# A change to a kernel

A Trainium2 kernel in raw Bass. Each change is traced through the code before it is run; then its result is given, and at the end why.

## The inputs

From the reference program:

~~~python
D_MODEL = 1024
BATCH = 1
SEQ = 512
DEPTH = 1
CTX_LEN = 256
GRID_W = 64
N_MOD = 6
POOL_WINDOWS = (2, 4, 8, 16)
N_POOL_GROUPS = len(POOL_WINDOWS)
POOL_GROUP_DIM = D_MODEL // 8
D_POOL = N_POOL_GROUPS * POOL_GROUP_DIM
HEAD_DIM = 64
N_HEADS = D_MODEL // HEAD_DIM
D_RWKV = N_HEADS * HEAD_DIM
N_DIR = 2
LORA_W = 64
LORA_A = 64
LORA_G = 128
SHORT_CONV = 3
D_CONV = 3 * D_RWKV + N_DIR * LORA_W + N_DIR * LORA_A + LORA_G
N_BRANCHES = 2
D_IN = D_POOL + D_CONV + N_BRANCHES * D_MODEL
GN_EPS = 64e-5
RMS_EPS = 1e-6
DECAY_OFFSET = 0.5
N_GROUPS = 4
EXPERTS_PER_GROUP = 8
N_EXPERTS = N_GROUPS * EXPERTS_PER_GROUP
TOP_K = 2
D_EXPERT = D_MODEL // 4
kernel_name = 'hybrid_pool_rwkv7_hmoe_dit'
_drawn_inputs = setup_inputs
def setup_inputs(seed: int = 0) -> dict:
    key = jax.random.key(seed)
    ks = iter(jax.random.split(key, 40))
    L = DEPTH
    def nrm(shape, scale):
        return jax.random.normal(next(ks), shape, jnp.float32) * scale
    conv_base = jnp.array([0.25, 0.5, 0.25], jnp.float32)[None, :, None]
    return {
        'x': nrm((BATCH, SEQ, D_MODEL), 1.0),
        'c': nrm((BATCH, D_MODEL), 1.0),
        'ctx': nrm((BATCH, CTX_LEN, D_MODEL), 1.0),
        'c_ctx': nrm((D_MODEL,), 1.0),
        'ada_w': nrm((L, D_MODEL, N_MOD * D_MODEL), 0.5 * D_MODEL ** -0.5),
        'ada_b': nrm((L, N_MOD * D_MODEL), 0.02),
        'norm_gains': 1.0 + nrm((L, 4, D_MODEL), 0.05),
        'w_in': nrm((L, D_MODEL, D_IN), D_MODEL ** -0.5),
        'conv_w': conv_base + nrm((L, SHORT_CONV, D_CONV), 0.05),
        'pool_w': nrm((L, N_POOL_GROUPS, POOL_GROUP_DIM, POOL_GROUP_DIM), POOL_GROUP_DIM ** -0.5),
        'pool_scale': 1.0 + nrm((L, D_POOL), 0.05),
        'pool_proj': nrm((L, D_POOL, D_MODEL), D_POOL ** -0.5),
        'w0': jax.random.uniform(next(ks), (L, N_DIR, D_RWKV), jnp.float32, -6.0, 0.0),
        'w2': nrm((L, N_DIR, LORA_W, D_RWKV), 0.1),
        'a0': nrm((L, N_DIR, D_RWKV), 0.5),
        'a2': nrm((L, N_DIR, LORA_A, D_RWKV), 0.1),
        'g2': nrm((L, LORA_G, D_RWKV), LORA_G ** -0.5),
        'k_k': 0.85 + nrm((L, D_RWKV), 0.05),
        'k_a': 1.0 + nrm((L, D_RWKV), 0.05),
        'r_k': nrm((L, N_HEADS, HEAD_DIM), 0.1),
        'lnx_w': 1.0 + nrm((L, D_RWKV), 0.05),
        'lnx_b': nrm((L, D_RWKV), 0.02),
        'rwkv_proj': nrm((L, D_RWKV, D_MODEL), D_RWKV ** -0.5),
        'w_out': nrm((L, D_MODEL, D_MODEL), D_MODEL ** -0.5),
        'router_group_w': nrm((L, D_MODEL, N_GROUPS), D_MODEL ** -0.5),
        'router_group_b': nrm((L, N_GROUPS), 0.01),
        'router_expert_w': nrm((L, D_MODEL, N_EXPERTS), D_MODEL ** -0.5),
        'router_expert_b': nrm((L, N_EXPERTS), 0.01),
        'expert_w_gate': nrm((L, N_EXPERTS, D_MODEL, D_EXPERT), D_MODEL ** -0.5),
        'expert_w_up': nrm((L, N_EXPERTS, D_MODEL, D_EXPERT), D_MODEL ** -0.5),
        'expert_w_down': nrm((L, N_EXPERTS, D_EXPERT, D_MODEL), D_EXPERT ** -0.5),
    }
def setup_inputs(seed=0):
    import zlib
    import numpy as np
    out = dict(_drawn_inputs(seed))
    spreads = {}
    factors = {'lnx_b': 3.52}
    for name, (base, spread) in spreads.items():
        noise = np.random.default_rng([zlib.crc32(name.encode()), seed]).standard_normal(out[name].shape)
        drawn = base * np.exp(spread * noise) if base else spread * noise
        out[name] = __import__('jax').numpy.asarray(drawn.astype(out[name].dtype))
    for name, factor in factors.items():
        out[name] = (out[name] * factor).astype(out[name].dtype)
    return out
~~~

## The kernel

This version passes the check below. Parts that the changes do not touch are left out, as marked.

~~~python
from contextlib import ExitStack
import concourse.bass as bass
import numpy as np
from concourse import mybir
F32 = mybir.dt.float32
U32 = mybir.dt.uint32
I32 = mybir.dt.int32
ALU = mybir.AluOpType
ACT = mybir.ActivationFunctionType
AX = mybir.AxisListType
ds = bass.ds
P = 128
D = 1024
KT = D // P
SEQ, CTX = 512, 256
TOK = CTX + SEQ
HD = 64
C = 64
CTX_CHUNKS, LAT_CHUNKS = CTX // C, SEQ // C
# ... lines 20 to 46 left out
def pool_table():
    rows = SEQ // GRID_W
# ... lines 49 to 56 left out
    out = [np.kron(mean(rows, w), mean(GRID_W, w)) - np.eye(SEQ) for w in WINDOWS]
    return np.ascontiguousarray(np.stack(out).reshape(4, SEQ // P, P, SEQ).transpose(0, 2, 1, 3).astype(np.float32))
# ... lines 59 to 74 left out
def modulation(nc, g, I):
    with ExitStack() as ctx:
        sb = lambda n, s, d=F32: ctx.enter_context(nc.sbuf_tensor(n, s, d))
        sem = lambda n: ctx.enter_context(nc.semaphore(n))
# ... lines 79 to 84 left out
        bias = sb("ada_bias", [1, 6 * D])
# ... lines 86 to 88 left out
        ps = [ctx.enter_context(nc.psum_tensor(f"mod_ps{k}", [P, 512], F32)) for k in range(4)]
        pt = [ctx.enter_context(nc.psum_tensor(f"mod_pt{k}", [P, 4, P], F32)) for k in range(4)]
# ... lines 91 to 94 left out
        with nc.Block() as block:
            @block.sync
            def _(sp):
                sp.dma_start(cvec[:, :, :], I["cvecs"]).then_inc(small, 16)
                sp.dma_start(bias[:, :], I["ada_b"]).then_inc(small, 16)
# ... lines 100 to 113 left out
            def _(act):
                act.wait_ge(small, 64)
                act.activation(sig[:, :, :], cvec[:, :, :], ACT.Sigmoid).then_inc(silu_ready, 1)
                for n in range(NF):
                    act.wait_ge(first_done, n + 1)
                    act.activation(first[:, n * 512:n * 512 + 512], ps[n % 2][:, :], ACT.Copy).then_inc(first_read, 1)
                for n in range(NR):
                    act.wait_ge(rest_done, n + 1)
                    act.activation(rest[:, n, :], ps[2 + n % 2][:, :], ACT.Copy).then_inc(rest_read, 1)
# ... lines 123 to 146 left out
            def _(pe):
                pe.wait_ge(small, 64)
                pe.wait_ge(lhs_ready, 1)
                for n in range(NF):
# ... lines 151 to 155 left out
                    pe.matmul(ps[n % 2][:, :], ones[:, :], bias[:, n * 512:n * 512 + 512], start=False, stop=True).then_inc(first_done, 1)
# ... lines 157 to 162 left out
                for n in range(NR):
# ... lines 164 to 167 left out
                    pe.matmul(ps[2 + n % 2][:, :], ones[:, :], bias[:, (NF + n) * 512:(NF + n + 1) * 512], start=False, stop=True).then_inc(rest_done, 1)
def norm_and_turn(nc, g, I):
    with ExitStack() as ctx:
        sb = lambda n, s, d=F32: ctx.enter_context(nc.sbuf_tensor(n, s, d))
        sem = lambda n: ctx.enter_context(nc.semaphore(n))
# ... lines 173 to 175 left out
        sq = sb("x_sq", [P, D])
        st = sb("x_stat", [P, 4, NT])
        tmp = sb("x_tmp", [P, KT, P])
        pt = [ctx.enter_context(nc.psum_tensor(f"x_pt{k}", [P, KT, P], F32)) for k in range(2)]
# ... lines 180 to 182 left out
        with nc.Block() as block:
            @block.sync
            def _(sp):
                for t in range(NT):
                    src = I["ctx"][t * P:t * P + P, :] if t < CTX // P else I["x"][(t - 2) * P:(t - 1) * P, :]
                    sp.dma_start(xs[:, t, :], src).then_inc(loaded[t], 16)
            @block.scalar
            def _(act):
                for t in range(NT):
                    act.wait_ge(loaded[t], 16)
                    act.activation(sq[:, :], xs[:, t, :], ACT.Square, accum_out=st[:, 0, t:t + 1])
# ... lines 194 to 197 left out
            def _(dve):
# ... lines 199 to 203 left out
                for t in range(NT + 1):
# ... lines 205 to 208 left out
                    if t >= 1:
                        s = t - 1
                        which = 1 if s < CTX // P else 0
                        scale = g["mod"][:, KT:2 * KT, which:which + 1].to_broadcast([P, KT, P])
                        shift = g["mod"][:, 0:KT, which:which + 1].to_broadcast([P, KT, P])
                        dve.wait_ge(turned, s + 1)
                        dve.tensor_tensor(tmp[:, :, :], pt[s % 2][:, :, :], scale, ALU.mult).then_inc(evac, 1)
                        dve.drain()
                        dve.tensor_tensor(g["hT"][:, :, s * P:s * P + P], tmp[:, :, :], shift, ALU.add)
# ... lines 218 to 227 left out
def low_rank_inputs(nc, g, I):
    with ExitStack() as ctx:
        sb = lambda n, s, d=F32: ctx.enter_context(nc.sbuf_tensor(n, s, d))
        sem = lambda n: ctx.enter_context(nc.semaphore(n))
        w = sb("lr_w", [P, 3, KT, P])
        y = sb("lr_y", [P, 3, TOK])
        ps = [[ctx.enter_context(nc.psum_tensor(f"lr_ps{j}{k}", [P, 512], F32)) for k in range(2)] for j in range(3)]
        wl, mm, cv = sem("lr_loaded"), sem("lr_mm"), sem("lr_conv")
        hT, xw, xa, xg, chan = g["hT"], g["xw"], g["xa"], g["xg"], g["chan"]
        with nc.Block() as block:
# ... lines 238 to 241 left out
            def _(pe):
                pe.wait_ge(wl, 16)
                for j in range(3):
                    for part, (a, n) in enumerate(((CTX, SEQ), (0, CTX))):
                        if j == 2 and part == 1:
                            continue
                        for k in range(KT):
                            last = pe.matmul(ps[j][part][:, 0:n], w[:, j, k, :], hT[:, k, a:a + n], start=(k == 0), stop=(k == KT - 1))
                    last.then_inc(mm, 1)
            @block.vector
            def _(dve):
# ... lines 253 to 255 left out
                for j in range(3):
                    dve.wait_ge(mm, j + 1)
                    tap = lambda q: chan[:, 16 + 3 * j + q:17 + 3 * j + q]
                    for part, (a, n) in enumerate(((CTX, SEQ), (0, CTX))):
# ... lines 260 to 273 left out
            def _(act):
# ... lines 275 to 279 left out
                act.activation(xg[:, :], y[:, 2, CTX:TOK], ACT.Sigmoid)
def prepare(nc, g, I):
    with ExitStack() as ctx:
        sb = lambda n, s, d=F32: ctx.enter_context(nc.sbuf_tensor(n, s, d))
        sem = lambda n: ctx.enter_context(nc.semaphore(n))
# ... lines 285 to 296 left out
        rkd = sb("pr_rkd", [P, SEQ])
# ... lines 298 to 300 left out
        bank = [ctx.enter_context(nc.psum_tensor(f"pr_ps{j}", [P, 512], F32)) for j in range(8)]
# ... lines 302 to 308 left out
        hT, heads = g["hT"], g["mask"]("heads")
# ... lines 310 to 313 left out
        lat = slice(CTX, TOK)
        parts = ((CTX, SEQ), (0, CTX))
# ... lines 316 to 319 left out
        with nc.Block() as block:
# ... lines 321 to 357 left out
            def _(pe):
                pe_o.start(pe)
                with pe.Fori(0, KT // 2) as i:
                    for u in range(2):
# ... lines 362 to 364 left out
                        def project(name):
                            j, _y, lat_bank, ctx_bank, _q = mixed[name]
                            for kt in range(KT):
                                last = pe.matmul(lat_bank[:, :], wv[:, j * KT + kt, :], hT[:, kt, lat], start=(kt == 0), stop=(kt == KT - 1))
                            if ctx_bank is not None:
                                for kt in range(KT):
                                    last = pe.matmul(ctx_bank[:, 0:CTX], wv[:, j * KT + kt, :], hT[:, kt, 0:CTX], start=(kt == 0), stop=(kt == KT - 1))
# ... lines 372 to 399 left out
            def _(act):
                act_o.start(act)
                with act.Fori(0, KT // 2) as i:
                    for u in range(2):
# ... lines 404 to 406 left out
                        def tap(name, used):
# ... lines 408 to 412 left out
                            last = act.activation(y[:, lat], b[:, :], ACT.Copy, scale=pr(q + 1))
                            if bc is not None:
                                last = act.activation(y[:, 0:CTX], bc[:, 0:CTX], ACT.Copy, scale=pr(q + 1))
                            act_o.done(f"tap_{name}", last)
                        def sig(name):
# ... lines 418 to 420 left out
                            for part, (a, n) in enumerate(parts):
                                last = act.activation(y[:, d, a:a + n], pair[part][:, 0:n], ACT.Sigmoid, bias=pr(p0))
# ... lines 423 to 433 left out
                        for d in range(2):
# ... lines 435 to 437 left out
                            act.activation(e_in[:, :], cum[:, d, :], ACT.Exp, scale=-DECAY)
                            act.activation(e_out[:, :], cum[:, d, :], ACT.Exp, scale=DECAY)
                            act_o.done(f"exp{d}", act.activation(e_prev[:, :], cumx[:, d, :], ACT.Exp, scale=-DECAY))
                            if d == 0:
                                act.wait_ge(dve_s, dve_o.value("guard", m))
                                act.activation(norm[:, :], norm[:, :], ACT.Ln)
                                act.drain()
                                act_o.done("rnorm", act.activation(rnorm[:, :], norm[:, :], ACT.Exp, scale=-0.5))
# ... lines 446 to 459 left out
            def _(dve):
# ... lines 461 to 468 left out
                dve.tensor_scalar(g["mean_w"], g["mask"]("heads"), 1.0 / HD, None, ALU.mult)
                with dve.Fori(0, KT // 2) as i:
                    for u in range(2):
# ... lines 472 to 477 left out
                        for name in ("k", "r", "v"):
# ... lines 479 to 485 left out
                            todo = [(b, CTX, SEQ)] + ([(bc, 0, CTX)] if bc is not None else [])
# ... lines 487 to 500 left out
                        for d in range(2):
                            f = slice(None, None, 1 if d == 0 else -1)
                            rs = reset[:, d, :, :].rearrange("p c t -> p (c t)")
                            dve.wait_ge(act_s, act_o.value(f"sig_w{d}", m))
                            dve.tensor_tensor_scan(cum[:, d, f], rs[:, f], s_dec[:, d, f], 0.0, ALU.mult, ALU.add)
# ... lines 506 to 528 left out
    sb = lambda nm, s: ctx.enter_context(nc.sbuf_tensor(nm, s, F32))
# ... lines 530 to 537 left out
def recurrence(nc, g, part, S, q):
# ... lines 539 to 542 left out
    with ExitStack() as ctx:
        sb = lambda nm, s, d=F32: ctx.enter_context(nc.sbuf_tensor(f"{nm}_{part}", s, d))
        sem = lambda nm: ctx.enter_context(nc.semaphore(f"{nm}_{part}"))
        KR, KRs, bd, W, Arb, PC, yc = (q[x] for x in ("KR", "KRs", "bd", "W", "Arb", "PC", "yc"))
        inputs = ["B", "Kh", "V"]
        bank = [ctx.enter_context(nc.psum_tensor(f"rc_ps{j}_{part}", [P, H, P], F32)) for j in range(8)]
# ... lines 549 to 558 left out
        before = {x: stages[j - 2] for j, x in enumerate(stages)}
        before.update(SX="G32", Xt="X32", U="Xt", S="U", Y="SX", B="Y" if with_y else "SX", Kh="S")
# ... lines 561 to 571 left out
        with nc.Block() as block:
# ... lines 573 to 618 left out
            def _(pe):
                pe_o.start(pe)
                with pe.Fori(0, n) as i:
# ... lines 622 to 644 left out
                    for stage in ("B", "Kh"):
                        for d, h in dh:
                            if stage == "B" and h == 0:
                                pe.wait_ge(loaded[d], (i + 1) * 16 * (1 + 2 * len(inputs)))
# ... lines 649 to 701 left out
            def _(act):
                act_o.start(act)
                with act.Fori(0, n) as i:
                    for d in range(2):
                        for h in range(2):
                            act.wait_ge(pe_s, pe_o.value(f"B.{h}@{d}", i))
                            act_o.done(f"M.{h}@{d}", act.activation(
                                half(W[d]["M"], h).rearrange("p h (a t) -> p h a t", a=2),
                                ps("B", d, h)[:, :, 0:C].unsqueeze(2).to_broadcast([P, H, 2, C]), ACT.Copy, scale=-1.0))
                    def copy(stage, dst, scale=1.0):
                        for d in range(2):
                            for h in range(2):
                                act.wait_ge(pe_s, pe_o.value(f"{stage}.{h}@{d}", i))
                                act_o.done(f"{stage}.{h}@{d}", act.activation(half(W[d][dst], h), ps(stage, d, h)[:, :, :], ACT.Copy, scale=scale))
# ... lines 716 to 721 left out
                    for d in range(2):
                        for h in range(2):
# ... lines 724 to 726 left out
                            if with_y:
                                act.activation(half(yc[d], h), ps("SX", d, h)[:, :, C:P], ACT.Copy)
                            for hh in range(2):
                                q = slice(64 * hh, 64 * hh + 64)
                                last = act.activation(W[d]["XT"][q, H * h:H * h + H, q], ps("SX", d, h)[q, :, 0:C], ACT.Copy)
# ... lines 732 to 735 left out
            def _(pool):
                if part == 0:
                    for x in inputs:
                        pool.memset(bd[1][x][:, :, :], 0.0)
                    pool.drain().then_inc(cleared, 1)
                pool_o.start(pool)
                with pool.Fori(0, n) as i:
                    for d in range(2):
                        pool.wait_ge(pe_s, pe_o.value(f"SX.1@{d}", i, 1))
                        pool.wait_ge(loaded[d], (i + 1) * 16 * (1 + 2 * len(inputs)))
                        pool.sem_inc(g["noted"]["pool"], 1)
                        pool_o.done(f"KR.{d}", pool.tensor_copy(KRs[d][:, :, :, :], KR[d][:, :, :, :]))
                    for d in range(2):
                        pool.wait_ge(pe_s, pe_o.value(f"U.1@{d}", i, 1))
                        pool.sem_inc(g["noted"]["pool"], 1)
                        pool_o.done(f"I.{d}", pool.tensor_copy(W[d]["Tt"][:, :, :], g["ident"].unsqueeze(1).to_broadcast([P, KT, P])))
            @block.vector
            def _(dve):
                if part == 0:
                    for x in inputs:
                        dve.memset(bd[0][x][:, :, :], 0.0)
                    dve.drain().then_inc(cleared, 1)
                    for d in range(2):
                        dve.memset(W[d]["XT"][:, :, :], 0.0)
                        dve.memset(S[d][:, :, :], 0.0)
                    dve.drain()
                dve_o.start(dve)
                mask = lambda nm: g["mask"](nm).unsqueeze(1).to_broadcast([P, H, P])
                dh = [(d, h) for d in range(2) for h in range(2)]
                with dve.Fori(0, n) as i:
                    dve.drain()
                    for d in range(2):
                        chunk = dve.snap(i + first) if d == 0 else dve.snap(i * -1 + (first + n - 1))
                        dve.tensor_copy(PC[:, d, :], g["decay_end"][:, d, ds(chunk, 1), :].rearrange("p a i -> p (a i)"))
                    def product(stage, d, h):
                        dve.wait_ge(pe_s, pe_o.value(f"{stage}.{h}@{d}", i))
                        return ps(stage, d, h)
                    both = lambda d: g["mask"](("up_both", "low_both")[d])
                    for d, h in dh:
                        src = product("B", d, h)
                        dve.wait_ge(act_s, act_o.value(f"M.{h}@{d}", i))
                        if with_y:
                            dve_o.done(f"B.{h}@{d}", dve.tensor_tensor(half(Arb[d], h), src[:, :, C:P], both(d)[:, C:P].unsqueeze(1).to_broadcast([P, H, C]), ALU.mult))
                        else:
                            dve.sem_inc(dve_s, 1)
                            dve_o.next += 1
                    for d, h in dh:
                        dve.wait_ge(pool_s, pool_o.value(f"I.{d}", i))
                        dve.sem_inc(g["noted"]["dve"], 1)
                        dve_o.done(f"Tt1.{h}@{d}", dve.copy_predicated(half(W[d]["Tt"], h), mask(sets[d][0]).bitcast(U32), half(W[d]["M"], h)))
                    for d, h in dh:
                        src = product("Kh", d, h)
                        dve_o.done(f"Kh.{h}@{d}", dve.tensor_tensor(half(W[d]["Ak"], h), src[:, :, :], both(d).unsqueeze(1).to_broadcast([P, H, P]), ALU.mult))
                    for b in (*LEVELS, 32):
                        for d, h in dh:
                            src = product(f"X{b}", d, h)
                            dve.sem_inc(g["noted"]["dve"], 1)
                            mk = mask(f"{sets[d][1]}{b}" if b < 32 else sets[d][2]).bitcast(U32)
                            dve_o.done(f"X{b}.{h}@{d}", dve.copy_predicated(half(W[d]["T" if b < 32 else "Tt"], h), mk, src[:, :, :]))
                    if with_y:
                        for d, h in dh:
                            src = product("Y", d, h)
                            dve_o.done(f"Y.{h}@{d}", dve.tensor_tensor(half(yc[d], h), half(yc[d], h), src[:, :, 0:C], ALU.add))
                    for d, h in dh:
                        src = product("S", d, h)
                        dve.tensor_tensor(half(S[d], h), half(S[d], h), src[:, :, :], ALU.add)
                        dve.drain()
                        dve_o.done(f"S.{h}@{d}", dve.tensor_tensor(half(S[d], h), half(S[d], h), PC[:, d, H * h:H * h + H].unsqueeze(2).to_broadcast([P, H, P]), ALU.mult))
def pool_buffers(nc, ctx):
    sb = lambda n, s: ctx.enter_context(nc.sbuf_tensor(n, s, F32))
    space = sb("pl_w_box", [P, KT * D])
    return {"w": space[:, 0:KT * 512].rearrange("p (k n) -> p k n", k=KT), "pw": sb("pl_pw", [P, 4, P]), "u": sb("pl_u", [P, SEQ // P, 512]),
            "box": space[:, KT * 512:].rearrange("p (j t n) -> p j t n", j=2, n=SEQ), "w_out": space[:, :].rearrange("p (k n) -> p k n", k=KT),
            "pw_loaded": ctx.enter_context(nc.semaphore("pl_pw_loaded")),
            "loaded": ctx.enter_context(nc.semaphore("pl_loaded")), "boxed": [ctx.enter_context(nc.semaphore(f"pl_box{j}")) for j in range(2)]}
def read_out(nc, g, I, ry, pb):
    with ExitStack() as ctx:
        sb = lambda n, s, d=F32: ctx.enter_context(nc.sbuf_tensor(n, s, d))
        sem = lambda n: ctx.enter_context(nc.semaphore(n))
        g2, b2 = sb("ro_g2", [P, D]), sb("ro_b2", [P, KT])
# ... lines 816 to 826 stand in the diff
        gate, gated = sem("ro_gates"), sem("ro_gated")
        chan = g["chan"]
        N = 2 * KT
        with nc.Block() as block:
            @block.sync
            def _(sp):
                sp.dma_start(pb["w"][:, :, :], I["w_pool"]).then_inc(pb["loaded"], 16)
                sp.dma_start(g2[:, :], I["g2"]).then_inc(loaded, 16)
                for d in range(2):
                    sp.dma_start(y[:, d, :, :, :].rearrange("p c k t -> p c (k t)"),
                                 g["y_chunks"][d:d + 1, :].rearrange("a (c p n) -> (a p) c n", c=LAT_CHUNKS, p=P)).then_inc(y_loaded[d], 16)
                sp.dma_start(pb["pw"][:, :, :], I["pool_w"]).then_inc(pb["pw_loaded"], 16)
                for j in range(2):
                    sp.dma_start(pb["box"][:, j, :, :], I["pool_box"][j]).then_inc(pb["boxed"][j], 16)
            @block.tensor
# ... lines 842 to 851 stand in the diff
                for q in range(8):
                    pool_input(q)
                pe.wait_ge(loaded, 16)
                for j in range(N + 2):
                    if j < N and j % 2 == 1:
                        pool_input(8 + j // 2)
                    if j < N:
                        if j < 2:
                            pe.wait_ge(y_loaded[j], 16)
                        if j >= 2:
                            pe.wait_ge(cen_s, j - 1)
                        pe.matmul(means[j % 2][:, :], g["mean_w"], tile(j % 2, j // 2), start=True, stop=True).then_inc(mean_s, 1)
# ... lines 864 to 882 stand in the diff
                    if j < N:
                        act.wait_ge(cen_s, j + 1)
                        if j >= 2:
                            act.wait_ge(var_s, j - 1)
                        act.activation(by_chunk(sq[:, j % 2, :]), tile(j % 2, j // 2), ACT.Square).then_inc(sq_s, 1)
                    if j >= 2:
# ... lines 889 to 914 stand in the diff
                            dve.drain()
                            dve.tensor_tensor(by_chunk(out), tile(0, k), tile(1, k), ALU.add)
                            dve.drain()
                            dve.tensor_scalar(out, out, chan[:, 25 + k:26 + k], b2[:, k:k + 1], ALU.mult, ALU.add)
                            dve.drain()
# ... lines 920 to 926 stand in the diff
        sb = lambda n, s, d=F32: ctx.enter_context(nc.sbuf_tensor(n, s, d))
        sem = lambda n: ctx.enter_context(nc.semaphore(n))
        pw, u, box, boxed = pb["pw"], pb["u"], pb["box"], pb["boxed"]
        diff = sb("pl_diff", [P, 4, SEQ])
        ps = [ctx.enter_context(nc.psum_tensor(f"pl_ps{k}", [P, SEQ], F32)) for k in range(8)]
        d_ps, d_sb, y_ps = sem("pl_d_ps"), sem("pl_d_sb"), sem("pl_y_ps")
        with nc.Block() as block:
            @block.sync
            def _(sp):
                for j in (2, 3):
                    sp.wait_ge(d_ps, j - 1)
                    sp.dma_start(box[:, j % 2, :, :], I["pool_box"][j]).then_inc(boxed[j % 2], 16)
                next_loads(sp)
            @block.tensor
            def _(pe):
                pe.wait_ge(pb["pw_loaded"], 16)
                def make(j):
                    pe.wait_ge(d_sb, j + 1)
                    pe.matmul(ps[j][:, :], pw[:, j, :], diff[:, j, :], start=True, stop=True).then_inc(y_ps, 1)
                for j in range(4):
                    pe.wait_ge(boxed[j % 2], 16 * (j // 2 + 1))
                    for t in range(NT):
                        last = pe.matmul(ps[4 + j][:, :], u[:, t, j * P:j * P + P], box[:, j % 2, t, :], start=(t == 0), stop=(t == NT - 1))
                    last.then_inc(d_ps, 1)
                    if j:
                        make(j - 1)
                make(3)
            @block.vector
            def _(dve):
                for j in range(4):
                    dve.wait_ge(d_ps, j + 1)
                    dve.tensor_copy(diff[:, j, :], ps[4 + j][:, :]).then_inc(d_sb, 1)
            @block.scalar
            def _(act):
                for j in range(4):
                    act.wait_ge(y_ps, j + 1)
                    act.activation(py[:, j, :], ps[j][:, :], ACT.Copy, scale=g["chan"][:, 41 + j:42 + j])
MG = 2 * KT + 4 + KT
def merge_buffers(nc, ctx):
    return ctx.enter_context(nc.sbuf_tensor("mg_w", [P, 2, MG, P], F32)), [ctx.enter_context(nc.semaphore(f"mg_loaded{u}")) for u in range(2)]
def merge(nc, g, I, py, ry, merged, w, loaded, next_loads):
    with ExitStack() as ctx:
        sb = lambda n, s, d=F32: ctx.enter_context(nc.sbuf_tensor(n, s, d))
        sem = lambda n: ctx.enter_context(nc.semaphore(n))
        sig = sb("mg_sig", [P, 2, 2, SEQ])
        ps = [[ctx.enter_context(nc.psum_tensor(f"mg_ps{u}{k}", [P, SEQ], F32)) for k in range(4)] for u in range(2)]
        pe_s, act_s, dve_s = sem("mg_pe"), sem("mg_act"), sem("mg_dve")
        pe_o = Order(pe_s, ["gp", "gr", "pp", "rp"])
        act_o = Order(act_s, ["gp", "gr"])
        dve_o = Order(dve_s, ["pp", "rp", "out"])
        hT = g["hT"]
        NW = P * MG * P
        with nc.Block() as block:
            @block.sync
            def _(sp):
                next_loads(sp)
                with sp.Fori(0, KT // 2 - 1) as i:
                    for u in range(2):
                        at = sp.snap(i * 2 * NW + (u + 2) * NW)
                        sp.wait_ge(pe_s, i * 8 + 4 * u + 4)
                        sp.dma_start(w[:, u, :, :], flat(I["w_merge"], at, NW).rearrange("(p m n) -> p m n", p=P, m=MG)).then_inc(loaded[u], 16)
            @block.tensor
            def _(pe):
                with pe.Fori(0, KT // 2) as i:
                    for u in range(2):
                        m = i * 2 + u
                        pe.wait_ge(loaded[u], (i + 1) * 16)
                        pe.wait_ge(dve_s, i * 6)
                        for name, w0, n, src in (("gp", 0, KT, None), ("gr", KT, KT, None), ("pp", 2 * KT, 4, py), ("rp", 2 * KT + 4, KT, ry)):
                            for k in range(n):
                                rhs = hT[:, k, CTX:TOK] if src is None else src[:, k, :]
                                last = pe.matmul(ps[u]["gp gr pp rp".split().index(name)][:, :], w[:, u, w0 + k, :], rhs, start=(k == 0), stop=(k == n - 1))
                            pe_o.done(name, last)
            @block.scalar
            def _(act):
                with act.Fori(0, KT // 2) as i:
                    for u in range(2):
                        m = i * 2 + u
                        for k, name in enumerate(("gp", "gr")):
                            act.wait_ge(pe_s, m * 4 + k + 1)
# ... lines 1007 to 1021 left out
def project_out(nc, g, I, merged, x1, logits, w, w_loaded):
    NT = SEQ // P
    with ExitStack() as ctx:
        sb = lambda n, s, d=F32: ctx.enter_context(nc.sbuf_tensor(n, s, d))
        sem = lambda n: ctx.enter_context(nc.semaphore(n))
# ... lines 1027 to 1029 left out
        sq = sb("po_sq", [P, D])
# ... lines 1031 to 1033 left out
        ps = [ctx.enter_context(nc.psum_tensor(f"po_ps{k}", [P, D], F32)) for k in range(2)]
        pt = ctx.enter_context(nc.psum_tensor("po_pt", [P, KT, P], F32))
        pl = ctx.enter_context(nc.psum_tensor("po_pl", [P, NT, P], F32))
# ... lines 1037 to 1042 left out
        with nc.Block() as block:
# ... lines 1044 to 1088 left out
            def _(act):
                for t in range(NT):
                    act.wait_ge(pe_m, t + 1)
                    act.activation(sq[:, :], ps[t % 2][:, :], ACT.Square, accum_out=st[:, t, 0:1])
# ... lines 1093 to 1096 left out
                    act.activation(sq[:, :], x1[:, t, :], ACT.Square, accum_out=st[:, t, 4:5])
# ... lines 1098 to 1103 left out
                    act.activation(fT[:, t % 2, :, :], pt[:, :, :], ACT.Copy).then_inc(act_fT, 1)
# ... lines 1105 to 1139 left out
def route(nc, g, I, logits, R, w, wl):
    NT = SEQ // P
    with ExitStack() as ctx:
        sb = lambda n, s, d=F32: ctx.enter_context(nc.sbuf_tensor(n, s, d))
        sem = lambda n: ctx.enter_context(nc.semaphore(n))
# ... lines 1145 to 1159 left out
        ps = ctx.enter_context(nc.psum_tensor("rt_ps", [P, NT + 1, NE], F32))
        pt = ctx.enter_context(nc.psum_tensor("rt_pt", [P, TILES], F32))
# ... lines 1162 to 1165 left out
        with nc.Block() as block:
# ... lines 1167 to 1193 left out
            def _(act):
                act.wait_ge(ex, 1)
                act.activation(eg[:, :, :], tg[:, :, :], ACT.Exp).then_inc(ex_done, 1)
                act.wait_ge(ex, 2)
                act.activation(e2[:, :, :], mb[:, :, :], ACT.Exp).then_inc(ex_done, 1)
# ... lines 1199 to 1210 left out
            def _(dve):
# ... lines 1212 to 1257 left out
                gate = lambda j: R["gate"][:, j, :].unsqueeze(2)
                tt(gate(0), m1[:, :, :], w1[:, :, :], ALU.mult)
                tt(gate(1), gate(0), e2[:, :, :], ALU.mult)
# ... lines 1261 to 1299 left out
def experts(nc, g, I, R, w, wl):
    with ExitStack() as ctx:
        sb = lambda n, s, d=F32: ctx.enter_context(nc.sbuf_tensor(n, s, d))
        sem = lambda n: ctx.enter_context(nc.semaphore(n))
# ... lines 1304 to 1308 left out
        hT = sb("ex_hT", [P, 2, 2, P])
        y = sb("ex_y", [P, 2, D])
        p_x = ctx.enter_context(nc.psum_tensor("ex_px", [P, KT, P], F32))
        p_gu = [ctx.enter_context(nc.psum_tensor(f"ex_pgu{u}", [P, 2 * FE], F32)) for u in range(2)]
        p_h = [ctx.enter_context(nc.psum_tensor(f"ex_ph{u}", [P, 2, P], F32)) for u in range(2)]
        p_y = ctx.enter_context(nc.psum_tensor("ex_py", [P, D], F32))
# ... lines 1315 to 1317 left out
        steps = ("idx", "turned", "xT", "gu", "sig", "h", "hturned", "hT", "down", "y")
# ... lines 1319 to 1335 left out
        def down(pe, u, v):
            for q in range(2):
                for k in range(2):
                    last = pe.matmul(p_y[:, q * 512:q * 512 + 512], hT[:, v, k, :], dn(u)[:, k, q * 512:q * 512 + 512], start=(k == 0), stop=(k == 1))
            return last
        def copy_xT(act, v):
            return act.activation(xT[:, v, :, :], p_x[:, :, :], ACT.Copy)
        def sigmoid(act, v):
            return act.activation(sg[:, v, :], p_gu[v][:, 0:FE], ACT.Sigmoid)
        def copy_y(act, v):
            return act.activation(y[:, v, :], p_y[:, :], ACT.Copy)
# ... lines 1347 to 1350 left out
        def copy_hT(dve, v):
            return dve.tensor_copy(hT[:, v, :, :], p_h[v][:, :, :])
# ... lines 1353 to 1363 left out
        with nc.Block() as block:
# ... lines 1365 to 1399 left out
            def _(pe):
# ... lines 1401 to 1407 left out
                def make_down(t, u):
                    pe.wait_ge(s["hT"], t + 1)
# ... lines 1410 to 1456 left out
            def _(dve):
# ... lines 1458 to 1460 left out
                def make_hT(t, v):
                    dve.wait_ge(s["hturned"], t + 1)
                    copy_hT(dve, v).then_inc(s["hT"], 1)
# ... lines 1464 to 1479 left out
        with nc.Block() as block:
# ... lines 1481 to 1507 left out
            def _(pe):
                def body(i):
# ... lines 1510 to 1516 left out
                    pe.wait_ge(s["hT"], i + 1)
# ... lines 1518 to 1530 left out
            def _(dve):
                def body(i):
# ... lines 1533 to 1535 left out
                    copy_hT(dve, 0).then_inc(s["hT"], 1)
                spill(dve, body)
def combine(nc, g, I, R, x1, out):
    NT = SEQ // P
    with ExitStack() as ctx:
        sb = lambda n, s, d=F32: ctx.enter_context(nc.sbuf_tensor(n, s, d))
        sem = lambda n: ctx.enter_context(nc.semaphore(n))
# ... lines 1543 to 1545 left out
        sq = sb("cb_sq", [P, D])
# ... lines 1547 to 1549 left out
        with nc.Block() as block:
# ... lines 1551 to 1565 left out
            def _(act):
                for t in range(NT):
                    act.wait_ge(acc_s, t + 1)
                    act.activation(sq[:, :], acc[:, t, :], ACT.Square, accum_out=st[:, t, 0:1])
# ... lines 1570 to 1573 left out
            def _(dve):
                dve.wait_ge(loaded, 32)
                dve.tensor_tensor(gt[:, :], gt[:, :], gain[:, :], ALU.mult)
                for t in range(NT):
                    dve.wait_ge(gath[t], 32)
                    dve.tensor_scalar(rows[:, t, 0, :], rows[:, t, 0, :], R["gate"][:, 0, t:t + 1], None, ALU.mult)
                    dve.drain()
                    dve.scalar_tensor_tensor(out=acc[:, t, :], in0=rows[:, t, 1, :], scalar=R["gate"][:, 1, t:t + 1], in1=rows[:, t, 0, :], op0=ALU.mult, op1=ALU.add).then_inc(acc_s, 1)
# ... lines 1582 to 1590 left out
def layout(a):
# ... lines 1592 to 1619 left out
    out["g2"] = L["g2"]
# ... lines 1621 to 1623 left out
    gates = tiles(win[:, 512 + 3456:])
    pp, rp = (w.reshape(-1, P, KT, P).transpose(2, 1, 0, 3) for w in (L["pool_proj"], L["rwkv_proj"]))
    out["w_merge"] = np.concatenate([gates[0:KT], gates[KT:], pp, rp], 2).reshape(KT, P, MG * P)
# ... lines 1627 to 1634 left out
def program(nc, I, out):
    with ExitStack() as ctx:
        sb = lambda n, s, d=F32: ctx.enter_context(nc.sbuf_tensor(n, s, d))
# ... lines 1638 to 1647 left out
        g["hT"] = sb("hT", [P, KT, TOK])
        g["xg"] = sb("xg_sb", [P, SEQ])
        g["bonus"] = sb("bonus_sb", [P, KT, SEQ])
        g["decay_end"] = sb("decay_end", [P, 2, CHUNKS, KT])
        g["small"] = sb("small_sb", [P, 4])
        g["gn_eps"] = g["small"][:, 0:1]
        mean_w = sb("mean_w", [P, P])
        g["mean_w"] = mean_w[:, :]
        modulation(nc, g, I)
        norm_and_turn(nc, g, I)
        with ExitStack() as inner:
            g["xw"] = inner.enter_context(nc.sbuf_tensor("xw_sb", [P, 2, TOK], F32))
            g["xa"] = inner.enter_context(nc.sbuf_tensor("xa_sb", [P, 2, TOK], F32))
            low_rank_inputs(nc, g, I)
            prepare(nc, g, I)
        x1 = g["hT"][:, :, :].rearrange("p k t -> p (k t)")[:, 0:SEQ * KT].rearrange("p (t e) -> p t e", e=D)
        logits = sb("logits", [P, SEQ // P, 36])
        g["f_dram"] = dram("f_rows", [SEQ, D])
        g["slot_tok"] = dram("slot_tok", [TILES * SLOTS, 1])
        g["y_dram"] = dram("y_rows", [TILES * SLOTS, D])
        with ExitStack() as mixers:
# ... lines 1669 to 1674 left out
            ry, merged = msb("rwkv_y", [P, KT, SEQ]), msb("merged", [P, KT, SEQ])
            pb = pool_buffers(nc, mixers)
            read_out(nc, g, I, ry, pb)
            py = msb("pool_y", [P, 4, SEQ])
# ... lines 1679 to 1682 left out
            pooling(nc, g, I, py, pb, load_merge)
            w_out, w_out_loaded = pb["w_out"], mixers.enter_context(nc.semaphore("w_out_loaded"))
# ... lines 1685 to 1688 left out
        R = {"slot": sb("slot", [P, 2, SEQ // P], U32), "gate": sb("gate", [P, 2, SEQ // P]), "tok": sb("tok", [P, TILES], U32),
# ... lines 1690 to 1696 left out
def kernel(**inputs):
# ... lines 1698 to 1700 left out
    arrays = {f"in_{k}": v for k, v in layout(inputs).items()}
    aps = {k[3:]: nc.dram_tensor(k, v.shape, mybir.dt.from_np(v.dtype), kind="ExternalInput").ap() for k, v in arrays.items()}
    out = nc.dram_tensor("out", (1, SEQ, D), F32, kind="ExternalOutput").ap()
# ... lines 1704 to 1706 left out
~~~

## The check

Each version is built for the chip and then run in the instruction-level simulator with its race detector on. The run must end, and the outputs must be finite and agree with the reference within bounds. A version can fail by a data race, a semaphore race, a deadlock, NaN or inf, wrong values, a read of memory that it has not written, or a refusal by the build. The simulator fills memory that was never written with NaN and refuses most reads of bytes that still belong to an earlier tile.

## Change 1, to the kernel above

~~~diff
--- before.py
+++ after.py
@@ -816,11 +816,11 @@
         y = sb("ro_y", [P, 2, LAT_CHUNKS, KT, C])
         tile = lambda d, k: y[:, d, :, k, :]
         by_chunk = lambda x: x.rearrange("p (c t) -> p c t", t=C)
-        sq, rs = sb("ro_sq", [P, 2, SEQ]), sb("ro_rs", [P, 2, SEQ])
-        gates = [ctx.enter_context(nc.psum_tensor(f"ro_gate{k}", [P, SEQ], F32)) for k in range(2)]
+        sq, rs = sb("ro_sq", [P, 2, SEQ]), sb("ro_rs", [P, 4, SEQ])
+        gates = ctx.enter_context(nc.psum_tensor("ro_gates", [P, SEQ], F32))
         means = [ctx.enter_context(nc.psum_tensor(f"ro_mean{k}", [P, SEQ], F32)) for k in range(2)]
-        varis = [ctx.enter_context(nc.psum_tensor(f"ro_var{k}", [P, SEQ], F32)) for k in range(2)]
-        inputs = [ctx.enter_context(nc.psum_tensor(f"ro_pool{k}", [P, 512], F32)) for k in range(2)]
+        varis = [ctx.enter_context(nc.psum_tensor(f"ro_var{k}", [P, SEQ], F32)) for k in range(4)]
+        inputs = ctx.enter_context(nc.psum_tensor("ro_pool", [P, 512], F32))
         u_made, u_read = sem("ro_u_made"), sem("ro_u_read")
         loaded, y_loaded = sem("ro_loaded"), [sem(f"ro_y{k}") for k in range(2)]
         mean_s, cen_s, sq_s, var_s, rs_s, yn_s = sem("ro_means"), sem("ro_centred"), sem("ro_squared"), sem("ro_vars"), sem("ro_rstd"), sem("ro_normed")
@@ -842,10 +842,10 @@
             def _(pe):
                 def pool_input(j):
                     t = j // 4
-                    if j % 4 == 0 and t >= 2:
-                        pe.wait_ge(u_read, t - 1)
+                    if j % 4 == 0 and t >= 1:
+                        pe.wait_ge(u_read, t)
                     for k in (2 * (j % 4), 2 * (j % 4) + 1):
-                        last = pe.matmul(inputs[t % 2][:, :], g["hT"][:, k, CTX + t * P:CTX + t * P + P], pb["w"][:, k, :], start=(k == 0), stop=(k == KT - 1))
+                        last = pe.matmul(inputs[:, :], g["hT"][:, k, CTX + t * P:CTX + t * P + P], pb["w"][:, k, :], start=(k == 0), stop=(k == KT - 1))
                     if j % 4 == 3:
                         last.then_inc(u_made, 1)
                 pe.wait_ge(pb["loaded"], 16)
@@ -864,19 +864,19 @@
                     if j >= 2:
                         t = j - 2
                         pe.wait_ge(sq_s, t + 1)
-                        if t >= 2:
-                            pe.wait_ge(rs_s, t - 1)
-                        pe.matmul(varis[t % 2][:, :], g["mean_w"], sq[:, t % 2, :], start=True, stop=True).then_inc(var_s, 1)
+                        if t >= 4:
+                            pe.wait_ge(rs_s, t - 3)
+                        pe.matmul(varis[t % 4][:, :], g["mean_w"], sq[:, t % 2, :], start=True, stop=True).then_inc(var_s, 1)
                         if t % 2 == 1:
                             k = t // 2
-                            if k >= 2:
-                                pe.wait_ge(gated, k - 1)
-                            pe.matmul(gates[k % 2][:, :], g2[:, k * P:k * P + P], g["xg"][:, :], start=True, stop=True).then_inc(gate, 1)
+                            if k >= 1:
+                                pe.wait_ge(gated, k)
+                            pe.matmul(gates[:, :], g2[:, k * P:k * P + P], g["xg"][:, :], start=True, stop=True).then_inc(gate, 1)
             @block.scalar
             def _(act):
                 def read_input(t):
                     act.wait_ge(u_made, t + 1)
-                    act.activation(pb["u"][:, t, :], inputs[t % 2][:, :], ACT.Copy).then_inc(u_read, 1)
+                    act.activation(pb["u"][:, t, :], inputs[:, :], ACT.Copy).then_inc(u_read, 1)
                 read_input(0)
                 read_input(1)
                 for j in range(N + 2):
@@ -889,26 +889,27 @@
                         t = j - 2
                         if t % 2 == 1:
                             act.wait_ge(var_s, t + 1)
-                            if t >= 2:
-                                act.wait_ge(yn_s, t - 1)
+                            if t >= 4:
+                                act.wait_ge(yn_s, t - 3)
                             for v in range(2):
-                                act.activation(rs[:, v, :], varis[v][:, :], ACT.Ln, bias=g["gn_eps"])
+                                act.activation(rs[:, t % 4 - 1 + v, :], varis[t % 4 - 1 + v][:, :], ACT.Ln, bias=g["gn_eps"])
                             act.drain()
-                            act.activation(rs[:, :, :], rs[:, :, :], ACT.Exp, scale=-0.5).then_inc(rs_s, 2)
+                            two = rs[:, t % 4 - 1:t % 4 + 1, :]
+                            act.activation(two, two, ACT.Exp, scale=-0.5).then_inc(rs_s, 2)
                     if j in (7, 15):
                         read_input(2 + j // 8)
             @block.vector
             def _(dve):
                 dve.tensor_scalar(b2[:, :], chan[:, 33:41], 2.0, None, ALU.mult)
-                for j in range(N + 4):
+                for j in range(N + 5):
                     if j < N:
                         dve.wait_ge(mean_s, j + 1)
                         dve.tensor_tensor(tile(j % 2, j // 2), tile(j % 2, j // 2), by_chunk(means[j % 2][:, :]), ALU.subtract).then_inc(cen_s, 1)
-                    if j >= 3 and j - 3 < N:
-                        t = j - 3
+                    if j >= 5:
+                        t = j - 5
                         dve.wait_ge(rs_s, t + 1)
                         yt = tile(t % 2, t // 2)
-                        dve.tensor_tensor(yt, yt, by_chunk(rs[:, t % 2, :]), ALU.mult).then_inc(yn_s, 1)
+                        dve.tensor_tensor(yt, yt, by_chunk(rs[:, t % 4, :]), ALU.mult).then_inc(yn_s, 1)
                         if t % 2 == 1:
                             k = t // 2
                             out = ry[:, k, :]
@@ -920,7 +921,7 @@
                             dve.tensor_tensor(out, out, g["bonus"][:, k, :], ALU.add)
                             dve.drain()
                             dve.wait_ge(gate, k + 1)
-                            dve.tensor_tensor(out, out, gates[k % 2][:, :], ALU.mult).then_inc(gated, 1)
+                            dve.tensor_tensor(out, out, gates[:, :], ALU.mult).then_inc(gated, 1)
 def pooling(nc, g, I, py, pb, next_loads):
     NT = SEQ // P
     with ExitStack() as ctx:
~~~

### Trace

1. The hunks, in order.
- Hunk 1: `rs` grows from 2 to 4 slots. `gates` goes from two PSUM tensors to one, `varis` from two to four, `inputs` from two to one.
- Hunk 2: `pool_input` writes the single `inputs`; the wait becomes `u_read >= t` for t >= 1.
- Hunk 3: PE writes `varis[t % 4]` behind `rs_s >= t - 3`, and `gates` behind `gated >= k` for k >= 1; `read_input` reads the single `inputs`.
- Hunk 4: ACT uses `rs` slots `t % 4 - 1` and `t % 4` behind `yn_s >= t - 3`. The DVE loop runs to N + 5, with the normalise stage at t = j - 5 reading `rs[:, t % 4, :]`.
- Hunk 5: DVE reads the single `gates`.

2. PSUM space. Each tensor is [128, 512] fp32, 2 KiB per partition, one bank. Before: 2 + 2 + 2 + 2 = 8 banks. After: gates 1, means 2, varis 4, inputs 1 = 8 banks, which is what a partition has. The semaphore `sem("ro_gates")` now carries the same string as the PSUM tensor; the printed lines show no rule on that. SBUF: `rs` grows by 2 × 512 × 4 = 4096 bytes per partition. The total cannot be formed, since allocations in `program` are left out.

3. `inputs` with one bank. Does PE overwrite it before ACT has copied it out? The prologue runs `pool_input(0..3)` (t = 0, `u_made` = 1), then `pool_input(4)` waits `u_read >= 1`. ACT begins with `read_input(0)`: `act.wait_ge(u_made, 1)`, copy, `u_read` = 1. Group 1 then gives `u_made` = 2 and `read_input(1)` gives `u_read` = 2. In the loop, j = 1 runs `pool_input(8)` (t = 2), waiting `u_read >= 2`, already reachable. The group spans j = 1, 3, 5, 7 with `start=(k == 0)`, and no other matmul targets that bank, so the accumulation is undisturbed; `u_made` = 3 at j = 7. ACT runs `read_input(2)` at the end of its j = 7. PE at j = 9 runs `pool_input(12)`, waiting `u_read >= 3`. ACT's j = 7 needs `cen_s >= 8`, `var_s >= 6` (PE j = 7) and `yn_s >= 2`, none from PE's j = 9. The increments sit on the copy itself, so each overwrite follows a completed read. This part holds, provided `cen_s` reaches 8, which step 6 tests.

4. `varis` and `rs` with four slots. PE at t writes `varis[t % 4]`, last used by t - 4. `rs_s` moves by 2 after each odd t: 2 after t = 1, 4 after t = 3. At t = 4 the wait is `rs_s >= 1`, met at value 2, after the Ln of slots 0 and 1, the drain and the Exp. At t = 5 it is 2; at t = 15 it is 12, reached after ACT's t = 11, which read slots 2 and 3. The old code also waited on odd values (t = 2, `rs_s >= 1`), and the only increments come from one ACT stream. ACT at t = 5 writes `rs` slots 0 and 1 behind `yn_s >= 2`, the DVE reads of t = 0 and 1. At t = 15 it writes slots 2 and 3 behind `yn_s >= 12`, the reads of t = 10 and 11. At t = 1 and 3 the slots are fresh. Writer and reader indices agree: t = 6 goes to `varis[2]`, is read at ACT t = 7 with `7 % 4 - 1 + 0 = 2`, and DVE reads `rs[:, 2, :]`. No reuse is left open.

5. DVE loop range. `range(N + 5)` with `j >= 5` gives t = 0..15, sixteen normalise steps and eight `gated` increments. The dropped `j - 3 < N` test has no counterpart to need.

6. `gates` with one bank. Which DVE trip gives `gated` = k? The multiply for pair k runs at t = 2k + 1, so j = 2k + 6. Thus `gated` = 1 comes at the end of DVE j = 6, and `gated` = k at DVE j = 2k + 4. PE makes gate k at t = 2k + 1, so j = 2k + 3, behind `pe.wait_ge(gated, k)`. For k = 1: PE at j = 5 waits `gated >= 1`. DVE's trip j = 6 opens with `dve.wait_ge(mean_s, j + 1)`, that is `mean_s >= 7`, as 6 < N = 16. `mean_s` rises by one per mean matmul, the one of trip j giving j + 1, so value 7 needs PE's trip j = 6. That matmul stands in PE's stream after the wait at j = 5. Is there a cycle? PE j = 5 needs `gated` = 1, which needs DVE past `mean_s >= 7`, which needs PE j = 6. No other line increments `gated` or `mean_s`.

7. Is that point reached without an earlier stop? PE j = 0..5 issues means 0..5 (`mean_s` = 6); the waits `cen_s >= j - 1` are met by DVE j - 2. DVE j = 0..5 centres six tiles (`cen_s` = 6). ACT squares j = 0..5, with `var_s >= j - 1` from PE trip j: ACT j = 2 needs `var_s >= 1` from PE j = 2, which needs `sq_s >= 1` from ACT j = 0. PE j = 3 writes `varis[1]` and gate 0 without a wait (`gate` = 1). ACT j = 3 (t = 1) gives `rs_s` = 2. DVE j = 5 (t = 0) passes `rs_s >= 1`, `yn_s` = 1. PE j = 5 writes `varis[3]` (`var_s` = 4) and stops at `gated >= 1`. ACT j = 5 (t = 3) gives `rs_s` = 4, then ACT j = 6 stops at `cen_s >= 7`. DVE stops at `mean_s >= 7` with the value at 6. All three engines are held with `gated` = 0.

8. Contrast with the passing constants. There gate k waited `gated >= k - 1`, and DVE produced pair k at t = j - 3, j = 2k + 4. For k = 2, PE j = 7 needed `gated` = 1 from DVE j = 4, which needed only `mean_s >= 5`. The change moves the needed value up by one and its producer two trips later, which turns a slack of three trips into a deficit of one.

9. Races before the stop. Up to this state `gates` has one write and no read, `inputs` is covered by step 3, and `varis` slots 0..3 are each written once and read behind `var_s`. The `means` and `sq` waits are unchanged. No unordered access arises first.

10. Weighing. Space fits in PSUM, and SBUF growth is 4 KiB against a total that cannot be formed. The slot arithmetic of `inputs`, `varis` and `rs` is closed by its waits. The cycle between `pe.wait_ge(gated, 1)` at PE j = 5 and `dve.wait_ge(mean_s, 7)` at DVE j = 6 occurs on every schedule. The forecast is a deadlock in `read_out`.

Verdict before the run: it deadlocks (chance of passing: 2 in 100).

### Result

The version deadlocked.

~~~text
DeadlockException: Deadlock detected!
simulate(): machine quiescent with 15 timeline(s) still parked — deadlock:
  Core 0: DVE waits for PE, PE waits for DVE.
  The program has branches, so an instruction said to be still to come may never run.
  Core 0: DVE is stuck at I-4785 (TensorTensor, kernel.py:907): ro_means (Sem168) is 6 and must be >= 7. PE I-4587 (Matmult, kernel.py:863) would add 1, but comes 1 instruction after I-4585, where PE is stuck; 9 more instructions would add to it.
  Core 0: PE is stuck at I-4585 (Matmult, kernel.py:874): ro_gated (Sem175) is 0 and must be >= 1. DVE I-4796 (TensorTensor, kernel.py:924) would add 1, but comes 9 instructions after I-4785, where DVE is stuck; 7 more instructions would add to it.
  Core 0: PL is stuck at I-4919 (EventSemaphore): barrier_Pool_Activation_PE_DVE_SP_gather (Sem96) is 1 and must be >= 4. SP I-4991 (Drain, just before kernel.py:1687) would add 1, but comes 7 instructions after I-4917, where SP is stuck; 30 more instructions would add to it.
  Core 0: ACT is stuck at I-4698 (EventSemaphore, just before kernel.py:887): ro_centred (Sem169) is 6 and must be >= 7. DVE I-4785 (T
~~~

## Trying a fix

Step 6 found this cycle. PE at kernel.py:874 needs `ro_gated` 1, which DVE adds at kernel.py:924; DVE at kernel.py:907 has `ro_means` 6 and needs 7, which PE adds at kernel.py:863. The text breaks off in the ACT line.

~~~diff
--- before.py
+++ after.py
@@ -841,4 +841,8 @@
             @block.tensor
             def _(pe):
+                def make_gate(k):
+                    if k >= 1:
+                        pe.wait_ge(gated, k)
+                    pe.matmul(gates[:, :], g2[:, k * P:k * P + P], g["xg"][:, :], start=True, stop=True).then_inc(gate, 1)
                 def pool_input(j):
                     t = j // 4
@@ -868,9 +872,7 @@
                             pe.wait_ge(rs_s, t - 3)
                         pe.matmul(varis[t % 4][:, :], g["mean_w"], sq[:, t % 2, :], start=True, stop=True).then_inc(var_s, 1)
-                        if t % 2 == 1:
-                            k = t // 2
-                            if k >= 1:
-                                pe.wait_ge(gated, k)
-                            pe.matmul(gates[:, :], g2[:, k * P:k * P + P], g["xg"][:, :], start=True, stop=True).then_inc(gate, 1)
+                        if t >= 3 and t % 2 == 1:
+                            make_gate(t // 2 - 1)
+                make_gate(KT - 1)
             @block.scalar
             def _(act):
~~~

Gate k moves from PE trip 2k + 3 to 2k + 5, when `mean_s` is already 2k + 6; DVE trip 2k + 4 needs only 2k + 5. Gates 0 to 6 fall in trips 5 to 17, and gate 7 follows the loop, behind DVE trip 18. All eight increments of `gate` remain. DVE trip 6 now needs gate 0 from PE trip 5, which is reached. No space is added; the residual risk is a fault later in the program. Chance of passing: 93 in 100.

The patched version passed the check.

The run confirms that moving the gate matmul cures the cycle; the patched version was not run on a chip. The single `gates` bank, four `varis` and `rs` slots and DVE's `t = j - 5` all stay, and no wait is weakened. What it gives up is lead: PE issues gates 0 to 6 two trips later and gate 7 after its loop. The try's counts 2k + 6 and 2k + 5 hold for k up to 5; at gate 6, `mean_s` is 16 and DVE trip 16 waits for no mean. PE trip 2k + 4, after any mean matmul of that trip, is another place for gates 0 to 6; gate 7 would still follow the loop, whose last trip is 17.

## Why change 1 failed

The rule comes from the code: a wait cannot be met when the increment it needs depends on one that stands later in the waiter's own stream. Before the change, two `gates` banks, the wait `gated >= k - 1` and `t = j - 3` kept every needed mean matmul ahead of the wait. A chip would hang too (not run): the Trainium skill, Debugging Trainium Hangs, names unsatisfiable semaphore waits as a cause.

The trace in hindsight. Step 6 decided it, and step 7 reached the reported state.

Step 4 holds on a recount: `rs_s` is 12 after t = 11 and `11 % 4 - 1` is 2. Step 8 holds as well: PE j = 7 needed DVE j = 4 and through it `mean_s >= 5`, issued at PE j = 4, three trips earlier.

Step 2 left the SBUF total and the shared string `ro_gates` open; the failing version was built and ran as far as the deadlock, and the patched version passed, which settles both.

To carry over. When a buffer loses a slot or its reader is moved to a later trip, find the trip that frees it, list the waits that the reader's stream passes up to that point, and check that none of their increments, directly or through another engine, depends on one that stands after the writer's wait in the writer's stream.
